# A change to a kernel

A Trainium2 kernel in Tile. Each change is traced through the code before it is run; then its result is given, and at the end why.

## The inputs

From the reference program:

~~~python
D_MODEL = 1024
BATCH = 1
SEQ = 128
DEPTH = 4
DEC_BATCH = 1
DEC_SEQ = 256
PAST_LEN = 128
GRID_W = 64
N_MIXERS = 3
N_SSD_LAYERS = (DEPTH + 2) // 3
N_CONV_LAYERS = (DEPTH + 1) // 3
N_DIFF_LAYERS = DEPTH // 3
SSM_D_INNER = 2 * D_MODEL
SSM_HEAD_DIM = 64
SSM_HEADS = SSM_D_INNER // SSM_HEAD_DIM
SSM_GROUPS = 8
SSM_STATE = 128
SSM_CONV = 3
SSM_CHUNK = 128
SSM_CONV_DIM = SSM_D_INNER + 2 * SSM_GROUPS * SSM_STATE
SSM_IN_DIM = SSM_D_INNER + SSM_CONV_DIM + 2 * SSM_HEADS
SHORT_CONV = 3
DIFF_HEAD_DIM = 64
DIFF_HEADS = D_MODEL // (2 * DIFF_HEAD_DIM)
Q_BLOCK = 128
ROPE_THETA = 10000.0
ROT_PAIRS_PER_AXIS = DIFF_HEAD_DIM // 4
FFN_DIM = 2816
FFN_CONV = 3
NORM_EPS = 1e-6
kernel_name = 'hybrid_diffusion_ssd_conv_diffattn_step'
~~~

The reference program's inputs, by name, type and shape:

~~~text
x_prompt: float32 [1, 128, 1024]
x_sample: float32 [1, 256, 1024]
state_ssm: float32 [1, 2, 2, 32, 64, 128]
cache_k: float32 [1, 1, 128, 16, 64]
cache_v: float32 [1, 1, 128, 8, 128]
c: float32 [1, 1024]
c_ctx: float32 [1024]
w_mod: float32 [4, 1024, 6144]
b_mod: float32 [4, 6144]
norm_g: float32 [4, 4, 1024]
ssd_w_in: float32 [2, 1024, 6208]
ssd_conv_w: float32 [2, 3, 4096]
ssd_conv_b: float32 [2, 4096]
ssd_dt_bias: float32 [2, 2, 32]
ssd_a_log: float32 [2, 2, 32]
ssd_d: float32 [2, 32]
ssd_norm_g: float32 [2, 2048]
ssd_w_out: float32 [2, 2048, 1024]
sc_w_in: float32 [1, 1024, 3072]
sc_conv_w: float32 [1, 3, 1024]
sc_w_out: float32 [1, 1024, 1024]
da_w_qkv: float32 [1, 1024, 3072]
da_lambda: float32 [1, 4, 64]
da_subln_g: float32 [1, 128]
da_w_out: float32 [1, 1024, 1024]
ffn_w_up: float32 [4, 1024, 5632]
ffn_conv_w: float32 [4, 3, 5632]
ffn_w_down: float32 [4, 2816, 1024]
~~~

## The kernel

This version passes the check below. Parts that the changes do not touch are left out, as marked.

~~~python
import math
from itertools import chain
from contextlib import ExitStack, contextmanager
import numpy as np
import concourse.bass as bass
import concourse.tile as tile
from concourse import mybir
F32 = mybir.dt.float32
F32R = mybir.dt.float32r
I32 = mybir.dt.int32
AF = mybir.ActivationFunctionType
ALU = mybir.AluOpType
AX = mybir.AxisListType
PSUM = bass.MemoryType.PSUM
DRAM = bass.MemoryType.DRAM
P = 128
D = 1024
KB = D // P
T = 384
NT = 3
DEPTH = 4
FFN = 2816
NF = FFN // P
DI = 2048
H = 32
HP = 64
G = 8
EPS = 1e-6
TOK = [(0, 128), (128, 128), (256, 128)]
COND = [0, 1, 1]
WR = 4
WS = 4
WM = 1
RB = 7
LATE = 6
HB = 2
PACE = (24, 31, 32, 37)
CB = 9
class Net:
    def __init__(self, ctx, tc, d, layers):
        self.tc, self.nc, self.d, self.layers = tc, tc.nc, d, layers
        pool = lambda name, bufs=1, **kw: ctx.enter_context(tc.tile_pool(name=name, bufs=bufs, **kw))
# ... lines 43 to 50 left out
        self.pm = pool("pm", 1, space=PSUM)
        self.V, self.S, self.GP, self.PE = self.nc.vector, self.nc.scalar, self.nc.gpsimd, self.nc.tensor
        self.consts()
    def load(self, out, src):
        self.nc.sync.dma_start(out, src)
    def psum(self, tag="mm"):
        return self.ps.tile([P, 512], F32, tag=tag, name=tag, bufs=self.banks[tag])
    @contextmanager
    def banked(self, **banks):
        with self.tc.tile_pool(name="ps", bufs=1, space=PSUM, reuse_waits="tile") as ps:
            self.ps, self.banks = ps, banks
            yield
    def consts(self):
        d, cp = self.d, self.cp
        def c(name, shape, src):
            t = cp.tile(shape, F32, name=name)
            self.load(t, src)
            return t
        self.mhalf = cp.tile([P, 1], F32, name="mhalf")
# ... lines 70 to 72 left out
        self.brow = cp.tile([P, 2, 512], F32, name="brow")
        self.V.memset(self.brow, 0.0)
        self.S.activation(self.sil, self.sil, AF.Silu)
    def consts2(self):
        d, cp = self.d, self.cp
        self.ident = cp.tile([P, P], F32, name="ident")
        self.load(self.ident, d["tri"][:, 0, :])
        raw = self.wp.tile([P, 1024], F32, tag="wr", name="tri", bufs=WR)
        tri = raw[:, :5 * P].rearrange("p (i q) -> p i q", i=5)
        self.load(tri, d["tri"][:, 1:6, :])
        trr = cp.tile([P, 5, P], F32R, name="trr")
# ... lines 84 to 86 left out
        self.ones1 = cp.tile([P, 1], F32, name="ones1")
        self.V.memset(self.ones1, 1.0)
    def tokens(self, lo, hi):
        d = self.d
        for t in range(lo, hi):
            xt = self.xp.tile([P, D], F32, name=f"x{t}")
            self.load(xt, d["x_prompt"] if t == 0 else d["x_sample"][(t - 1) * P:t * P, :])
            self.x.append(xt)
    def cm_chunks(self, src, nblk, m=P):
        per = max(1, 1024 // (nblk * m))
        return [(src[:, k * nblk * m:min(k + per, KB) * nblk * m], min(per, KB - k) * nblk * m) for k in range(0, KB, per)]
    def tm_chunks(self, src, nk):
        return [(src[hf, :, k * 512:(k + 2) * 512], 1024) for hf in range(2) for k in range(0, nk, 2)]
    def plan(self, l):
# ... lines 101 to 120 left out
    def ahead(self):
        while len(self.raws) < min(len(self.wplan), self.wpos + WS + WR - 1):
            src, m = self.wplan[len(self.raws)]
            raw = self.wp.tile([P, 1024], F32, tag="wr", name="wr", bufs=WR)
            self.load(raw[:, :m], src)
            self.raws.append(raw)
        while len(self.parts) < min(self.limit, self.wpos + WS):
            m = self.wplan[len(self.parts)][1]
            raw = self.raws[len(self.parts)]
            hi = self.wp.tile([P, 1024], F32R, tag="wh", name="wh", bufs=WS)
            lo = self.wp.tile([P, 1024], F32R, tag="wl", name="wl", bufs=WS)
# ... lines 132 to 134 left out
    def weights(self, n):
        self.ahead()
        assert self.wplan[self.wpos][1] == n
        self.wpos += 1
        return self.parts[self.wpos - 1]
    def mod_units(self, l):
        d = self.d
        res = self.modres[l] = {"done": set()}
        res["cm"] = self.mp.tile([P, 3, 4, 4, 2], F32, name=f"cm{l}")
        gd = res["gd"] = self.dp.tile([2, 2, D], F32, name=f"gd{l}")
        def load(s, kb):
            pool, tag, bufs = self.modbuf()
            raw = pool.tile([P, 2, 1024], F32, tag=tag, name=tag, bufs=bufs)
            self.load(raw, d["w_mod"][l, s, kb])
            return raw, tag
        def unit(s, kb, raws):
            if kb == 0:
                res["ps"] = self.pm.tile([P, 512], F32, tag="mod", name="modps")
                for j in range(4):
                    self.load(self.brow[32 * j:32 * j + 2], d["mrow"][l, s, j])
            acc = res["ps"]
            for j in range(4):
                self.PE.matmul(acc[32 * j:32 * j + 32, :], self.sil[:, kb, :],
                               raws[:, j // 2, (j % 2) * 512:(j % 2 + 1) * 512],
                               start=kb == 0, stop=kb == KB - 1, tile_position=(0, 32 * j))
            if kb == KB - 1:
                self.mod_finish(l, s, acc, res, gd)
        return [(lambda s=s, kb=kb: load(s, kb), lambda raw, s=s, kb=kb: unit(s, kb, raw)) for s in range(3) for kb in range(KB)]
    def mod_finish(self, l, s, acc, res, gd):
        R, scale = self.brow[:, 0, :], self.brow[:, 1, :]
        self.V.scalar_tensor_tensor(R, acc, self.addone[:, s:s + 1], R, op0=ALU.add, op1=ALU.add)
        self.V.tensor_tensor(R, R, scale, op=ALU.mult)
        tr = self.pt.tile([P, 4, P], F32, tag="tp", name="tp")
        for b in range(4):
            self.PE.transpose(tr[:, b, :], R[:, b * P:(b + 1) * P], self.ident)
        self.V.tensor_copy(res["cm"][:, s], tr.rearrange("p b (j c) -> p b j c", j=4)[:, :, :, 0:2])
        res["done"].add(s)
        for gate, j in ((0, 0), (0, 1)) if s == 1 else ((1, 2), (1, 3)) if s == 2 else ():
            self.nc.sync.dma_start(gd[gate, :, (j % 2) * 512:(j % 2 + 1) * 512], R[32 * j:32 * j + 2, :])
    def ab(self, l, which, kb, c):
        cm = self.modres[l]["cm"]
        b, hf = kb % 4, kb // 4
        if which == 0:
            A, B = cm[:, 0, b, 2 + hf, c:c + 1], cm[:, 0, b, hf, c:c + 1]
        else:
            A, B = cm[:, 2, b, hf, c:c + 1], cm[:, 1, b, 2 + hf, c:c + 1]
        return A, B
    def gates(self, l, gate):
        self.need(l, gate + 1)
        gt = []
        for c in range(2):
            g = self.op.tile([P, D], F32, tag=f"gate{c}", name="gate")
            self.load(g, self.modres[l]["gd"][gate, c, :].partition_broadcast(P))
            gt.append(g)
        return gt
    def modbuf(self):
        held = [tag for _, tag in self.modraw]
        for pool, tag, bufs in ((self.wp, "wm", WM), (self.op, "wx", self.room)):
            if held.count(tag) < bufs:
                return pool, tag, bufs
    def stock(self, n=99):
        while len(self.modraw) < min(WM + self.room, len(self.filler), n):
            self.modraw.append(self.filler[len(self.modraw)][0]())
    def fill(self, n, stock=99):
        for _ in range(n):
            if self.filler:
                self.stock(stock)
                self.filler.pop(0)[1](self.modraw.pop(0)[0])
    def pace(self, phase, n, of):
        lo, hi = self.goal[phase]
        self.fill(lo + (hi - lo) * n // of - (24 * len(self.layers) - len(self.filler)))
    def need(self, l, s):
        while s not in self.modres[l]["done"]:
            self.fill(1)
    def new_h(self):
        hh = [self.hp.tile([P, 4, T], F32R, name=f"hh{i}") for i in range(2)]
        hl = [self.hp.tile([P, 4, T], F32R, name=f"hl{i}") for i in range(2)]
        self.hh = [hh[k // 4][:, k % 4, :] for k in range(KB)]
        self.hl = [hl[k // 4][:, k % 4, :] for k in range(KB)]
        self._h4 = hh, hl
    def sums(self, src):
        s2 = self.sm.tile([P, 1], F32, tag="s2", name="s2", bufs=10)
        jk = self.op.tile([P, 512], mybir.dt.bfloat16, tag="jk", name="jk", bufs=1)
        self.S.activation(jk, src, AF.Square, scale=D ** -0.5, accum_out=s2)
        return s2
    def rstd(self, sa, sb, eps=EPS):
        m = self.sm.tile([P, 1], F32, tag="m", name="m")
        n = self.sm.tile([P, 1], F32, tag="n", name="n")
        r = self.sm.tile([P, 1], F32, tag="r", name="r")
        self.GP.tensor_scalar(m, sa, 1.0, eps, op0=ALU.mult, op1=ALU.add)
        self.GP.tensor_scalar(n, sb, 1.0, m, op0=ALU.mult, op1=ALU.add)
        self.GP.tensor_tensor(r, n, self.mhalf, op=ALU.pow)
        return r
    def halves(self, a):
        return [a[:, hf * 512:(hf + 1) * 512] for hf in range(2)]
    def normed(self, t, ss):
        r = self.rstd(*ss)
        xn = self.op.tile([P, D], F32, tag="xn", name="xn", bufs=2)
        (x0, x1), (n0, n1) = self.halves(self.x[t]), self.halves(xn)
        self.V.tensor_scalar(n0, x0, r, None, op0=ALU.mult)
        self.S.activation(n1, x1, AF.Copy, scale=r)
        return xn
    def turned(self, xn, banks=0):
        out = []
        for hf in range(2):
            tr = self.pt.tile([P, 4, P], F32, tag="tp", name="tp") if hf >= banks else self.psum().rearrange("p (b q) -> p b q", b=4)
            for b in range(4):
                self.PE.transpose(tr[:, b, :], xn[:, (hf * 4 + b) * P:(hf * 4 + b + 1) * P], self.ident)
            out.append(tr)
        return out
    def modulated(self, l, which, t, trs):
        o, n = TOK[t]
        hh, hl = self._h4
        for hf, tr in enumerate(trs):
            h32 = self.op.tile([P, 4, P], F32, tag="h32", name="h32", bufs=self.hbufs)
            for b in range(4):
                A, B = self.ab(l, which, hf * 4 + b, COND[t])
                if b == 3:
                    self.V.tensor_scalar(h32[:, b, :], tr[:, b, :], A, B, op0=ALU.mult, op1=ALU.add)
                else:
                    self.S.activation(h32[:, b, :], tr[:, b, :], AF.Identity, scale=A, bias=B)
            hi, lo = hh[hf][:, :, o:o + n], hl[hf][:, :, o:o + n]
            self.V.tensor_copy(hi, h32)
            (self.GP if hf == 1 and t < 2 else self.V).tensor_tensor(lo, h32, hi.bitcast(F32), op=ALU.subtract)
    def gated(self, t, hf, acc, gt, parts):
        tmp = self.op.tile([P, 512], F32, tag=f"rt{hf}", name="rt", bufs=3 - hf)
        s2 = self.sums(acc)
        self.V.tensor_tensor(tmp, acc, self.halves(gt[COND[t]])[hf], op=ALU.mult)
        parts[t, hf] = tmp, s2
    def residual(self, t, parts, eps=EPS):
        r = self.rstd(parts[t, 0][1], parts[t, 1][1], eps)
        out = []
        for hf, xs in enumerate(self.halves(self.x[t])):
            self.V.scalar_tensor_tensor(xs, parts[t, hf][0], r, xs, op0=ALU.mult, op1=ALU.add)
            out.append(self.sums(xs))
        return out
    def cm_block(self, chunks, nblk, b, m=P, tag="mm"):
        acc = self.psum(tag)[:, :T]
        ops = []
        for k0, nk, hi, lo in chunks:
            for k in range(nk):
                o = (k * nblk + b) * m
                ops += [(hi[:, o:o + m], self.hh[k0 + k]), (hi[:, o:o + m], self.hl[k0 + k]), (lo[:, o:o + m], self.hh[k0 + k])]
        for n, (w, h) in enumerate(ops):
            self.PE.matmul(acc[:m], w, h, start=n == 0, stop=n == len(ops) - 1)
        return acc
    def cm_weights(self, nblk, m=P):
        per = max(1, 1024 // (nblk * m))
        out = []
        for k in range(0, KB, per):
            nk = min(per, KB - k)
            out.append((k, nk) + tuple(self.weights(nk * nblk * m)))
        return out
    def tm_out(self, *args, room, **kw):
        with self.tc.tile_pool(name="out", bufs=1, reuse_waits="tile") as self.op:
            self.room, self.hbufs = room, HB
            self.stock()
            self._tm_out(*args, **kw)
            self.room = 0
    def _tm_out(self, l, gate, nk, prep, eps=None, then=None):
        self.goal["turn"] = self.goal["mid"] if gate == 0 else self.goal["end"]
        self.need(l, gate + 1)
        parts = {}
        self.limit = self.wpos + nk
        for hf in range(2):
            tags = ["yp", "yp", "mm"] if hf == 1 and "yp" in self.banks else ["mm"] * NT
            acc = [self.psum(g) for g in tags]
            n0 = nk - LATE if hf else nk
# ... lines 303 to 305 left out
            for k, t in order:
                while len(gs) < min(nk, k + 3):
                    gs.append(prep(len(gs)))
                if k // 2 == len(ws):
                    ws.append(self.weights(1024))
                hi, lo = self.halves(ws[k // 2][0])[k % 2], self.halves(ws[k // 2][1])[k % 2]
                gh, gl = gs[k]
                o, n = TOK[t]
                for i, (g, w) in enumerate(((gh, hi), (gh, lo), (gl, hi))):
                    self.PE.matmul(acc[t], g[:, o:o + n], w, start=k == 0 and i == 0, stop=k == nk - 1 and i == 2)
                if hf == 1 and k == nk - 1:
                    self.gated(t, 1, acc[t], gt, parts)
                    ss = self.residual(t, parts, EPS if eps is None else eps[t])
                    then(t, ss)
                    self.pace("turn", t + 1, NT)
# ... lines 321 to 323 left out
                    self.gated(t, 0, acc[t], gt, parts)
        self.limit = len(self.wplan)
        self.ahead()
    def conv(self, src, cw):
        t = self.cpool.tile([P, T], F32, tag="c", name="cv", bufs=self.cbufs)
        self.S.activation(t, src, AF.Copy, scale=cw[:, 1:2])
        for o, n in ((0, 128), (128, 256)):
            self.V.scalar_tensor_tensor(t[:, o + 1:o + n], src[:, o:o + n - 1], cw[:, 0:1], t[:, o + 1:o + n],
                                        op0=ALU.mult, op1=ALU.add)
            self.V.scalar_tensor_tensor(t[:, o:o + n - 1], src[:, o + 1:o + n], cw[:, 2:3], t[:, o:o + n - 1],
                                        op0=ALU.mult, op1=ALU.add)
        return t
    def split(self, src, hi, lo):
        self.S.activation(hi, src, AF.Copy)
        self.V.tensor_sub(lo, src, hi.bitcast(F32))
    def run(self):
        tc = self.tc
# ... lines 341 to 348 left out
        with tc.tile_pool(name="in", bufs=1, reuse_waits="tile") as self.op, self.banked(mm=5):
# ... lines 350 to 356 left out
            for t in range(NT):
                ss = [self.sums(x) for x in self.halves(self.x[t])]
                trs.append(self.turned(self.normed(t, ss), 2 if t < 2 else 1))
            self.new_h()
            for t in range(NT):
                self.modulated(l0, 0, t, trs[t])
            self.ahead()
        for n, l in enumerate(self.layers):
            nxt = self.layers[n + 1] if n + 1 < len(self.layers) else None
            marks = [8 if n == 0 else 24 * n + 16] + [24 * n + m for m in PACE]
            self.goal = dict(zip(("mix", "mid", "ffn", "end"), zip(marks, marks[1:])))
            def norm(t, ss, l, which):
                if t == 0:
                    self.new_h()
                for s in (which, 2 * which):
                    self.need(l, s)
                self.modulated(l, which, t, self.turned(self.normed(t, ss), 2 if t == 1 else 0))
            def mid(t, ss, l=l):
                norm(t, ss, l, 1)
            def end(t, ss, nxt=nxt):
                if nxt is None:
                    y = self.d["y_prompt"] if t == 0 else self.d["y_sample"][(t - 1) * P:t * P, :]
                    for dst, src in zip(self.halves(y), self.halves(self.x[t])):
                        self.nc.sync.dma_start(dst, src)
                else:
                    norm(t, ss, nxt, 0)
            with tc.tile_pool(name=f"mix{l}", bufs=1, reuse_waits="tile") as pl, self.banked(**({"mm": 5} if l % 3 == 1 else {"mm": 3, "yp": 2})):
                (self.ssd, self.short, self.attn)[l % 3](l, pl, mid)
            with tc.tile_pool(name=f"ffn{l}", bufs=1, reuse_waits="tile") as pl, self.banked(mm=5):
                self.ffn(l, pl, end)
    def ffn(self, l, pl, then):
        d = self.d
        cw = pl.tile([P, 2 * NF, 3], F32, name="fcw")
        self.load(cw, d["ffn_conv"][l])
        g = [pl.tile([P, T], F32, name=f"fg{i}") for i in range(NF)]
        with self.tc.tile_pool(name=f"up{l}", bufs=1, reuse_waits="tile") as self.cpool:
            self.cbufs = 7
            for i in range(NF):
                ch = self.cm_weights(2)
                pg = self.cm_block(ch, 2, 0)
                pv = self.cm_block(ch, 2, 1)
                tg = self.conv(pg, cw[:, i])
                tv = self.conv(pv, cw[:, NF + i])
                self.S.activation(tg, tg, AF.Silu)
                self.V.tensor_tensor(g[i], tg, tv, op=ALU.mult)
                self.pace("ffn", i + 1, NF)
        def prep(k):
            hi = pl.tile([P, T], F32R, tag="gh", name="gh", bufs=RB)
            lo = pl.tile([P, T], F32R, tag="gl", name="gl", bufs=RB)
            self.split(g[k], hi, lo)
            return hi, lo
        self.tm_out(l, 1, NF, prep, then=then, room=1)
    def short(self, l, pl, then):
        d = self.d
        cw = pl.tile([P, KB, 3], F32, name="scw")
        self.load(cw, d["sc_conv"])
        hi = [pl.tile([P, T], F32R, name=f"sgh{i}") for i in range(KB)]
        lo = [pl.tile([P, T], F32R, name=f"sgl{i}") for i in range(KB)]
        self.cpool, self.cbufs = pl, 7
        for i in range(KB):
# ... lines 417 to 420 left out
            cg = self.cpool.tile([P, T], F32, tag="c", name="cg", bufs=self.cbufs)
            self.S.activation(cg, pc, AF.Copy)
            self.V.tensor_tensor(cg, pu, cg, op=ALU.mult)
            t = self.conv(cg, cw[:, i])
            self.V.tensor_tensor(t, pb, t, op=ALU.mult)
            self.split(t, hi[i], lo[i])
            self.pace("mix", i + 1, KB)
        self.tm_out(l, 0, KB, lambda k: (hi[k], lo[k]), then=then, room=4)
    def ssd(self, l, pl, then):
        d, V, S, GP, PE = self.d, self.V, self.S, self.GP, self.PE
        j = l // 3
        cw = pl.tile([P, G, 4, 4], F32, name="cw")
        self.load(cw, d["ssd_conv"][j])
        dn = pl.tile([P, G, 2, 2], F32, name="dn")
        self.load(dn, d["ssd_dn"][j])
        y = [pl.tile([P, T], F32, name=f"y{i}") for i in range(2 * G)]
        ssq = pl.tile([P, T], F32, name="ssq")
        with self.tc.tile_pool(name=f"core{l}", bufs=1, reuse_waits="tile") as self.cpool:
            self.cbufs = CB
            self.ssd_core(l, j, self.cpool, cw, dn, y, ssq)
        sp = self.pt.tile([P, 512], F32, tag="tp", name="sps")
        for t in range(NT):
            PE.matmul(sp[:, t:t + 1], ssq[:, t * P:(t + 1) * P], self.ones1, start=True, stop=True)
        ep = pl.tile([P, NT], F32, name="ep")
        V.tensor_scalar(ep, sp[:, :NT], EPS / DI, EPS * EPS, op0=ALU.mult, op1=ALU.add)
        eps = [ep[:, t:t + 1] for t in range(NT)]
        with self.tc.tile_pool(name=f"yhl{l}", bufs=1, reuse_waits="tile") as yp:
            def prep(k):
                hi = yp.tile([P, T], F32R, tag="yh", name="yh", bufs=RB)
                lo = yp.tile([P, T], F32R, tag="yl", name="yl", bufs=RB)
                g = dn[:, k // 2, k % 2, 1:2]
                S.activation(hi, y[k], AF.Copy, scale=g)
                V.scalar_tensor_tensor(lo, y[k], g, hi.bitcast(F32), op0=ALU.mult, op1=ALU.subtract)
                return hi, lo
            self.tm_out(l, 0, 16, prep, eps=eps, then=then, room=1)
    def steps(self, j, keep, pl, between):
        d, V, S, GP, PE = self.d, self.V, self.S, self.GP, self.PE
        prm = pl.tile([P, 2, 64], F32, name="prm")
        self.load(prm[:, 0], d["ssd_dt_bias"][j].partition_broadcast(P))
        self.load(prm[:, 1], d["ssd_a_log"][j].partition_broadcast(P))
        na = pl.tile([P, 64], F32, name="na")
        wh, wl = self.weights(512)
        ps = self.cm_block([(0, KB, wh, wl)], 1, 0, 64)
        raw = pl.tile([64, T], F32, name="dtr")
        V.tensor_copy(raw, ps[:64])
        tr = self.pt.tile([P, 4, P], F32, tag="tp", name="tp")
        for t in range(NT):
            PE.transpose(tr[:, t, :64], raw[:, t * P:(t + 1) * P], self.ident[:64, :64])
        dt = keep.tile([P, NT, 64], F32, name="dt")
        tmp = lambda nm: self.cpool.tile([P, T], F32, tag="c", name=nm, bufs=self.cbufs)[:, :192].rearrange("p (t m) -> p t m", t=NT)
        u, z, q = tmp("dtu"), tmp("dtz"), tmp("dtq")
        bc = lambda a: a[:, None, :].to_broadcast([P, NT, 64])
        V.tensor_tensor(dt, tr[:, :NT, :64], bc(prm[:, 0]), op=ALU.add)
        V.scalar_tensor_tensor(u, dt, -1.0, dt, op0=ALU.mult, op1=ALU.max)
        S.activation(u, u, AF.Exp, scale=-1.0)
        S.activation(na, prm[:, 1], AF.Exp)
        V.tensor_scalar(z, u, 2.0, None, op0=ALU.add)
        V.reciprocal(z, z)
        V.tensor_tensor(z, z, u, op=ALU.mult)
        V.tensor_tensor(u, z, z, op=ALU.mult)
        V.tensor_scalar(q, u, 1.0 / 17, None, op0=ALU.mult)
        for k in (15, 13, 11, 9, 7, 5, 3):
            V.scalar_tensor_tensor(q, q, 1.0 / k, u, op0=ALU.add, op1=ALU.mult)
        V.scalar_tensor_tensor(z, q, 1.0, z, op0=ALU.add, op1=ALU.mult)
        V.tensor_scalar(dt, dt, 0.0, None, op0=ALU.max)
        V.scalar_tensor_tensor(dt, z, 2.0, dt, op0=ALU.mult, op1=ALU.add)
        adt = tmp("adt")
        ah = pl.tile([P, NT, 64], F32R, name="ah")
        al = pl.tile([P, NT, 64], F32R, name="al")
        V.scalar_tensor_tensor(adt, dt, -1.0, bc(na), op0=ALU.mult, op1=ALU.mult)
        V.tensor_copy(ah, adt)
        V.tensor_sub(al, adt, ah.bitcast(F32))
        between()
        rows = pl.tile([64, T], F32, name="rows")
        for dr, tri in ((0, self.Ur), (1, self.Lr)):
            ps = self.pt.tile([P, 512], F32, tag="tp", name="cum")
            for t in range(NT):
                for n, a in enumerate((ah, al)):
                    PE.matmul(ps[:64, t * P:(t + 1) * P], a[:, t, :], tri, start=n == 0, stop=n == 1)
            V.tensor_copy(rows[32 * dr:32 * dr + 32], ps[32 * dr:32 * dr + 32, :T])
        gd = self.dp.tile([NT, 2, 32, P], F32, name=f"acs{j}")
        for dr in range(2):
            self.nc.sync.dma_start(gd[:, dr].rearrange("t h q -> h t q"), rows[32 * dr:32 * dr + 32].rearrange("h (t q) -> h t q", t=NT))
        acs = keep.tile([P, NT, 64], F32, name="acs")
        tr = self.pt.tile([P, 4, P], F32, tag="tp", name="tp")
        for t in range(NT):
            PE.transpose(tr[:, t, :64], rows[:, t * P:(t + 1) * P], self.ident[:64, :64])
        V.tensor_copy(acs, tr[:, :NT, :64])
        a2 = lambda a: a.rearrange("p t m -> p (t m)")
        tot = self.pt.tile([P, 512], F32, tag="tp", name="tot")
        for n, a in enumerate((ah, al)):
            PE.matmul(tot[:, :192], self.onesr, a2(a), start=n == 0, stop=n == 1)
        fin = self.pt.tile([P, 512], F32, tag="tp", name="fin")
        f3 = fin[:, :192].rearrange("p (t m) -> p t m", t=NT)
        for dr, tri in ((0, self.SLr), (1, self.SUr)):
            for n, a in enumerate((ah, al)):
                PE.matmul(f3[:, :, 32 * dr:32 * dr + 32], tri, a[:, :, 32 * dr:32 * dr + 32], start=n == 0, stop=n == 1)
        wdt = keep.tile([P, NT, 64], F32, name="wdt")
        dec = keep.tile([P, NT, 64], F32, name="dec")
        S.activation(wdt, f3, AF.Exp)
        S.activation(dec, tot[:, :192].rearrange("p (t m) -> p t m", t=NT), AF.Exp)
        V.tensor_tensor(wdt, wdt, dt, op=ALU.mult)
        return dt, acs, gd, wdt, dec
    def ssd_core(self, l, j, keep, cw, dn, y, ssq):
        d, V, S, GP, PE = self.d, self.V, self.S, self.GP, self.PE
        h4 = lambda a: a.rearrange("p (h e) -> p h e", h=4)
        def convs(g, pr, out, tag="mm"):
            ch = self.cm_weights(2)
            for b in range(2):
                ps = self.cm_block(ch, 2, b, tag=tag)
                w = cw[:, g, 2 * pr + b]
                t = self.conv(ps, w)
                S.activation(t, t, AF.Silu, bias=w[:, 3:4])
                out.append(t)
                yield
        def gate(sz):
            ch = self.cm_weights(2)
            for b in range(2):
                ps = self.cm_block(ch, 2, b)
                sz.append(pl.tile([P, T], F32, tag="sz", name="sz", bufs=2))
                S.activation(sz[b], ps, AF.Silu)
                yield
        def gated(g, sz):
            for b in range(2):
                yb = y[2 * g + b]
                V.tensor_tensor(yb, yb, sz[b], op=ALU.mult)
                if g == 0 and b == 0:
                    S.activation(ssq, yb, AF.Square)
                else:
                    sq = self.cpool.tile([P, T], F32, tag="c", name="sq", bufs=self.cbufs)
                    S.activation(sq, yb, AF.Square)
                    GP.tensor_tensor(ssq, ssq, sq, op=ALU.add)
        def scan(g, blocks):
            Bc, Cc, X0, X1 = blocks
            abs_, hin = [], []
            for t in range(NT):
                ab = pl.tile([P, 2, 512], F32, tag="ab", name="ab", bufs=3)
                self.load(ab, gd[t, :, 4 * g:4 * g + 4, :].rearrange("r h q -> r (h q)").partition_broadcast(P))
                abs_.append(ab)
            st = lambda nm: pl.tile([P, 256], F32, tag="st", name=nm, bufs=5)
            for dr in range(2):
                s = st("h0")
                self.load(s, d["state"][j, dr, :, g * 256:(g + 1) * 256])
                hin.append(s)
            xt = pl.tile([P, NT, 256], F32, tag="xt", name="xt", bufs=2)
            bt = pl.tile([P, NT, P], F32, tag="bt", name="bt")
            for src, dst in ((Bc, bt), (X0, xt[:, :, 0:128]), (X1, xt[:, :, 128:256])):
                tr = self.pt.tile([P, 4, P], F32, tag="tp", name="tp")
                for t in range(NT):
                    PE.transpose(tr[:, t, :], src[:, t * P:(t + 1) * P], self.ident)
                S.activation(dst, tr[:, 0:3, :], AF.Copy)
            cbp = self.pt.tile([P, 4, P], F32, tag="tp", name="cbp")
            for t in range(NT):
                PE.matmul(cbp[:, t, :], Bc[:, t * P:(t + 1) * P], Cc[:, t * P:(t + 1) * P], start=True, stop=True)
            cb = pl.tile([P, 2, NT, P], F32, tag="cb", name="cb")
            for i, m in ((0, self.U), (1, self.L)):
                V.tensor_tensor(cb[:, i], cbp[:, :NT], m[:, None, :].to_broadcast([P, NT, P]), op=ALU.mult)
            tt = lambda nm: pl.tile([P, 512], F32, tag="e", name=nm, bufs=9)
            def decay(t):
                per = lambda a, dr: a[:, t, dr * 32 + 4 * g:dr * 32 + 4 * g + 4, None].to_broadcast([P, 4, P])
                cbd = lambda i: cb[:, i, t, None, :].to_broadcast([P, 4, P])
                e, f, w, u = tt("e"), tt("f"), tt("w"), tt("u")
                GP.tensor_tensor(h4(e), h4(abs_[t][:, 1]), per(acs, 1), op=ALU.subtract)
                V.tensor_tensor(h4(f), h4(abs_[t][:, 0]), per(acs, 0), op=ALU.subtract)
                GP.tensor_tensor(h4(w), cbd(1), per(dt, 1), op=ALU.mult)
                V.tensor_tensor(e, f, e, op=ALU.min)
                S.activation(e, e, AF.Exp)
                GP.tensor_tensor(h4(u), cbd(0), per(dt, 0), op=ALU.mult)
                V.tensor_tensor(w, w, u, op=ALU.add)
                V.tensor_tensor(w, w, e, op=ALU.mult)
                mv = [(xt[:, t, :], w)]
                if t:
                    ce = abs_[t]
                    S.activation(ce, ce, AF.Exp)
                    c3 = ce.rearrange("p r (h q) -> p (r h) q", h=4)
                    V.tensor_tensor(c3, c3, Cc[:, None, t * P:(t + 1) * P].to_broadcast([P, 8, P]), op=ALU.mult)
                    mv += [(hst[t, dr], ce[:, dr]) for dr in range(2)]
                return mv
            def states(t_dr):
                ps = self.pt.tile([P, 512], F32, tag="tp", name="sp")
                for n, (t, dr) in enumerate(t_dr):
                    hs = dr * 32 + 4 * g
                    xw = pl.tile([P, 256], F32, tag="xw", name="xw", bufs=2)
                    GP.tensor_tensor(h4(xw), h4(xt[:, t, :]), wdt[:, t, hs:hs + 4, None].to_broadcast([P, 4, HP]), op=ALU.mult)
                    PE.matmul(ps[:, n * 256:(n + 1) * 256], bt[:, t, :], xw, start=True, stop=True)
                for n, (t, dr) in enumerate(t_dr):
                    hs = dr * 32 + 4 * g
                    sp = ps[:, n * 256:(n + 1) * 256]
                    s = st("s")
                    if t == 0:
                        S.activation(s, sp, AF.Copy)
                        self.nc.sync.dma_start(d["new_state"][j, dr, :, g * 256:(g + 1) * 256], s)
                    else:
                        GP.tensor_tensor(h4(s), h4(hin[dr]), dec[:, t, hs:hs + 4, None].to_broadcast([P, 4, HP]), op=ALU.mult)
                        V.tensor_tensor(s, sp, s, op=ALU.add)
                        new[dr] = s
            def out(t, mv):
                for n, (a, m) in enumerate(mv):
                    for b in range(2):
                        for i in range(2):
                            hh = 2 * b + i
                            PE.matmul(yp[b][64 * i:64 * i + 64, t * P:(t + 1) * P], a[:, hh * HP:(hh + 1) * HP],
                                      m[:, hh * P:(hh + 1) * P], start=n == 0, stop=n == len(mv) - 1, tile_position=(0, 64 * i))
            new, hst = {}, {}
            yield
            states(((1, 0), (2, 1)))
            hst.update({(1, 0): hin[0], (2, 0): new[0], (2, 1): hin[1], (1, 1): new[1]})
            mv0 = decay(0)
            yield
            states(((0, 0), (0, 1)))
            mv1 = decay(1)
            yp = [self.psum("yp") for _ in range(2)]
            out(0, mv0)
            mv2 = decay(2)
            yield
            out(1, mv1)
            yield
            out(2, mv2)
            for b, X in ((0, X0), (1, X1)):
                V.scalar_tensor_tensor(y[2 * g + b], X, dn[:, g, b, 0:1], yp[b][:, :T], op0=ALU.mult, op1=ALU.add)
            yield
        cur = []
        with self.tc.tile_pool(name=f"steps{l}", bufs=1, reuse_waits="tile") as sp:
            dt, acs, gd, wdt, dec = self.steps(j, keep, sp, lambda: list(convs(0, 0, cur)) + list(convs(0, 1, cur, "yp")))
        with self.tc.tile_pool(name=f"scan{l}", bufs=1, reuse_waits="tile") as pl:
            for g in range(G):
# ... lines 647 to 650 left out
                for _ in range(5):
                    next(core)
                    next(proj, None)
                for _ in proj:
                    pass
# ... lines 656 to 658 left out
    def attn(self, l, pl, then):
        oh = [pl.tile([P, 2, T], F32R, name=f"oh{i}") for i in range(4)]
        ol = [pl.tile([P, 2, T], F32R, name=f"ol{i}") for i in range(4)]
        with self.tc.tile_pool(name=f"heads{l}", bufs=1, reuse_waits="tile") as hp:
            self.attn_core(l, hp, oh, ol)
        self.tm_out(l, 0, KB, lambda k: (oh[k // 2][:, k % 2, :], ol[k // 2][:, k % 2, :]), then=then, room=4)
    def attn_core(self, l, pl, oh, ol):
        d, V, S, GP, PE = self.d, self.V, self.S, self.GP, self.PE
        lam_init = 0.8 - 0.6 * math.exp(-0.3 * l)
        cs = pl.tile([P, 2, 2, 64], F32, name="cs")
        self.load(cs, d["rot"])
        gs = pl.tile([P, 1], F32, name="gs")
        self.load(gs, d["da_subln"])
        V.tensor_scalar(gs, gs, 1.0 - lam_init, None, op0=ALU.mult)
        lp = pl.tile([P, 2, 2, HP], F32, name="lp")
        self.load(lp, d["da_lambda"].partition_broadcast(P))
        V.tensor_tensor(lp[:, :, 0, :], lp[:, :, 0, :], lp[:, :, 1, :], op=ALU.mult)
        nl = pl.tile([P, 3], F32, name="nl")
        V.tensor_reduce(nl[:, 0:2], lp[:, :, 0, :], axis=AX.X, op=ALU.add)
        S.activation(nl[:, 0:2], nl[:, 0:2], AF.Exp)
        V.tensor_scalar(nl[:, 2:3], nl[:, 1:2], nl[:, 0:1], -lam_init, op0=ALU.subtract, op1=ALU.add)
        neglam = nl[:, 2:3]
        def proj(n, out):
            qT = pl.tile([P, 2, T], F32, tag="qT", name="qT", bufs=2)
            kT = pl.tile([P, 2, 4 * P], F32, tag="kT", name="kT", bufs=2)
            vt = [pl.tile([P, 256], F32, tag=f"vt{t}", name=f"vt{t}", bufs=2) for t in range(NT + 1)]
            out += [qT, kT, vt]
            cols = slice(256 * n, 256 * n + 256)
            self.load(kT[:, :, P:2 * P], d["cache_k"][:, 2 * n:2 * n + 2, :])
            self.load(vt[3], d["cache_v"][:, cols])
            for part in range(3):
                acc = [self.psum() for _ in range(NT)]
                for c in range(2):
                    hi, lo = self.weights(1024)
                    for t in range(NT):
                        o, m = TOK[t]
                        for k in range(4 * c, 4 * c + 4):
                            ws = slice((k % 4) * 256, (k % 4 + 1) * 256)
                            for i, (h, w) in enumerate(((self.hh, hi), (self.hh, lo), (self.hl, hi))):
                                PE.matmul(acc[t][:, :256], h[k][:, o:o + m], w[:, ws], start=k == 0 and i == 0,
                                          stop=k == KB - 1 and i == 2)
                    if c == 0:
                        yield
                for t in range(NT):
                    a = acc[t][:, :256]
                    if part == 2:
                        S.activation(vt[t], a, AF.Copy)
                        if t == 0:
                            self.nc.sync.dma_start(d["new_v"][:, cols], vt[t])
                        continue
                    r = pl.tile([P, 256], F32, tag="rot", name="rot", bufs=4)
                    if t == 0:
                        S.activation(r, a, AF.Copy)
                        if part == 1:
                            self.nc.sync.dma_start(d["new_k"][:, cols], r)
                    else:
                        r2 = pl.tile([P, 256], F32, tag="rot2", name="rot2", bufs=2)
                        h4 = lambda a: a.rearrange("p (h e) -> p h e", h=4)
                        v4 = lambda a: a.rearrange("p (h a e) -> p h a e", h=4, a=2)
                        V.tensor_tensor(h4(r), h4(a), cs[:, t - 1, 0, None, :].to_broadcast([P, 4, HP]), op=ALU.mult)
                        for b in range(2):
                            V.tensor_tensor(v4(r2)[:, :, b, :], v4(a)[:, :, 1 - b, :],
                                            cs[:, t - 1, 1, None, 32 * b:32 * b + 32].to_broadcast([P, 4, 32]), op=ALU.mult)
                        GP.tensor_tensor(r, r, r2, op=ALU.add)
                    tr = self.pt.tile([P, 4, P], F32, tag="tp", name="tp")
                    for b in range(2):
                        PE.transpose(tr[:, b, :], r[:, b * P:(b + 1) * P], self.ident)
                    dst = qT[:, :, t * P:(t + 1) * P] if part == 0 else kT[:, :, (0, 2, 3)[t] * P:(0, 2, 3)[t] * P + P]
                    S.activation(dst, tr[:, 0:2, :], AF.Copy)
                yield
        def core(n, qT, kT, vt):
            def scores(t, dh):
                ks = slice(0, P) if t == 0 else slice(P, 4 * P)
                w = P if t == 0 else 3 * P
                st = pl.tile([P, 8], F32, tag="st", name="st", bufs=4)
                ps = []
                for e in range(2):
                    sp = self.psum("yp")[:, :w]
                    PE.matmul(sp, qT[64 * e:64 * e + 64, dh, t * P:(t + 1) * P], kT[64 * e:64 * e + 64, dh, ks], start=True, stop=True)
                    ps.append(sp)
                p = [pl.tile([P, 3 * P], F32, tag="p", name="p", bufs=6)[:, :w] for e in range(2)]
                for e in range(2):
                    V.tensor_reduce(st[:, e:e + 1], ps[e], axis=AX.X, op=ALU.max)
                    GP.tensor_scalar(st[:, 2 + e:3 + e], st[:, e:e + 1], -0.125, 0.0, op0=ALU.mult, op1=ALU.add)
                    S.activation(p[e], ps[e], AF.Exp, bias=st[:, 2 + e:3 + e], scale=0.125, accum_out=st[:, 4 + e:5 + e])
                V.reciprocal(st[:, 6:7], st[:, 5:6])
                GP.tensor_scalar(st[:, 7:8], st[:, 6:7], st[:, 4:5], neglam, op0=ALU.mult, op1=ALU.mult)
                V.scalar_tensor_tensor(p[0], p[1], st[:, 7:8], p[0], op0=ALU.mult, op1=ALU.add)
                return p[0], st
            def values(t, dh, on, p, st):
                nk = 1 if t == 0 else 3
                tr = self.pt.tile([P, 4, P], F32, tag="tp", name="tp")
                for k in range(nk):
                    PE.transpose(tr[:, k, :], p[:, k * P:(k + 1) * P], self.ident)
                at = pl.tile([P, 3, P], F32, tag="at", name="at", bufs=2)
                S.activation(at[:, :nk, :], tr[:, :nk, :], AF.Copy)
                o = tr[:, 3, :]
                for k in range(nk):
                    v = vt[0] if t == 0 else vt[(3, 1, 2)[k]]
                    PE.matmul(o, at[:, k, :], v[:, dh * P:(dh + 1) * P], start=k == 0, stop=k == nk - 1)
                jk = pl.tile([P, P], mybir.dt.bfloat16, tag="jk", name="jk", bufs=1)
                S.activation(jk, o, AF.Square, scale=P ** -0.5, accum_out=st[:, 0:1])
                GP.tensor_scalar(st[:, 1:2], st[:, 4:5], st[:, 4:5], EPS, op0=ALU.mult, op1=ALU.mult)
                GP.tensor_scalar(st[:, 2:3], st[:, 0:1], 1.0, st[:, 1:2], op0=ALU.mult, op1=ALU.add)
                GP.tensor_tensor(st[:, 3:4], st[:, 2:3], self.mhalf, op=ALU.pow)
                V.tensor_scalar(on[:, dh, :], o, st[:, 3:4], None, op0=ALU.mult)
            def heads(t, on):
                tr = self.pt.tile([P, 4, P], F32, tag="tp", name="tp")
                for dh in range(2):
                    PE.transpose(tr[:, dh, :], on[:, dh, :], self.ident)
                hi, lo = [a[n][:, :, t * P:(t + 1) * P] for a in (oh, ol)]
                S.activation(hi, tr[:, 0:2, :], AF.Copy, scale=gs)
                V.scalar_tensor_tensor(lo, tr[:, 0:2, :], gs, hi.bitcast(F32), op0=ALU.mult, op1=ALU.subtract)
            work = [(t, dh) for t in range(NT) for dh in range(2)]
            cur = scores(*work[0])
            for i, (t, dh) in enumerate(work):
                nxt = scores(*work[i + 1]) if i + 1 < len(work) else None
                if dh == 0:
                    on = pl.tile([P, 2, P], F32, tag="on", name="on", bufs=2)
# ... lines 778 to 785 left out
        for n in range(4):
            nxt = []
            pr = proj(n + 1, nxt) if n < 3 else iter(())
            for _ in core(n, *qkv):
                next(pr, None)
            for _ in pr:
                pass
            qkv = nxt
            self.pace("mix", n + 1, 4)
def build(tc, d, layers=range(DEPTH)):
    with ExitStack() as ctx:
        Net(ctx, tc, d, list(layers)).run()
def layouts(i):
    f = lambda a: np.ascontiguousarray(a, dtype=np.float32)
    o = {}
    o["x_prompt"] = f(i["x_prompt"][0])
# ... lines 802 to 842 left out
    cw = np.concatenate([i["ssd_conv_w"], i["ssd_conv_b"][:, None]], axis=1)
# ... lines 844 to 870 left out
OUTS = {"y_prompt": (P, D), "y_sample": (2 * P, D), "new_state": (2, 2, P, DI), "new_k": (P, D), "new_v": (P, D)}
def kernel(**inputs):
# ... lines 873 to 877 left out
    for name, a in arrays.items():
        d[name] = nc.dram_tensor(f"in_{name}", a.shape, F32, kind="ExternalInput").ap()
    for name, shape in OUTS.items():
        d[name] = nc.dram_tensor(f"out_{name}", shape, F32, kind="ExternalOutput").ap()
# ... lines 882 to 889 left out
~~~

## The check

Each version is built for the chip and then run in the instruction-level simulator with its race detector on. The run must end, and the outputs must be finite and agree with the reference within bounds. A version can fail by a data race, a semaphore race, a deadlock, NaN or inf, wrong values, a read of memory that it has not written, or a refusal by the build. The simulator fills memory that was never written with NaN and refuses most reads of bytes that still belong to an earlier tile. Tile gives a tile its slot at its first write; tiles of one tag take their slots in the order in which the code first writes them, while other ready work may be reordered; a deadlock over slots is found when the kernel is built.

## Change 1, to the kernel above

~~~diff
--- before.py
+++ after.py
@@ -16,7 +16,8 @@
 P = 128
 D = 1024
 KB = D // P
-T = 384
+GAP = 2
+T = 384 + GAP
 NT = 3
 DEPTH = 4
 FFN = 2816
@@ -26,7 +27,8 @@
 HP = 64
 G = 8
 EPS = 1e-6
-TOK = [(0, 128), (128, 128), (256, 128)]
+TOK = [(0, 128), (128 + GAP, 128), (256 + GAP, 128)]
+TS = [slice(o, o + m) for o, m in TOK]
 COND = [0, 1, 1]
 WR = 4
 WS = 4
@@ -209,6 +211,8 @@
     def new_h(self):
         hh = [self.hp.tile([P, 4, T], F32R, name=f"hh{i}") for i in range(2)]
         hl = [self.hp.tile([P, 4, T], F32R, name=f"hl{i}") for i in range(2)]
+        for a in hh + hl:
+            self.V.memset(a[:, :, P:P + GAP].bitcast(F32), 0.0)
         self.hh = [hh[k // 4][:, k % 4, :] for k in range(KB)]
         self.hl = [hl[k // 4][:, k % 4, :] for k in range(KB)]
         self._h4 = hh, hl
@@ -327,11 +331,8 @@
     def conv(self, src, cw):
         t = self.cpool.tile([P, T], F32, tag="c", name="cv", bufs=self.cbufs)
         self.S.activation(t, src, AF.Copy, scale=cw[:, 1:2])
-        for o, n in ((0, 128), (128, 256)):
-            self.V.scalar_tensor_tensor(t[:, o + 1:o + n], src[:, o:o + n - 1], cw[:, 0:1], t[:, o + 1:o + n],
-                                        op0=ALU.mult, op1=ALU.add)
-            self.V.scalar_tensor_tensor(t[:, o:o + n - 1], src[:, o + 1:o + n], cw[:, 2:3], t[:, o:o + n - 1],
-                                        op0=ALU.mult, op1=ALU.add)
+        self.V.scalar_tensor_tensor(t[:, 1:], src[:, :T - 1], cw[:, 0:1], t[:, 1:], op0=ALU.mult, op1=ALU.add)
+        self.V.scalar_tensor_tensor(t[:, :T - 1], src[:, 1:], cw[:, 2:3], t[:, :T - 1], op0=ALU.mult, op1=ALU.add)
         return t
     def split(self, src, hi, lo):
         self.S.activation(hi, src, AF.Copy)
@@ -366,8 +367,6 @@
             marks = [8 if n == 0 else 24 * n + 16] + [24 * n + m for m in PACE]
             self.goal = dict(zip(("mix", "mid", "ffn", "end"), zip(marks, marks[1:])))
             def norm(t, ss, l, which):
-                if t == 0:
-                    self.new_h()
                 for s in (which, 2 * which):
                     self.need(l, s)
                 self.modulated(l, which, t, self.turned(self.normed(t, ss), 2 if t == 1 else 0))
@@ -440,7 +439,7 @@
             self.ssd_core(l, j, self.cpool, cw, dn, y, ssq)
         sp = self.pt.tile([P, 512], F32, tag="tp", name="sps")
         for t in range(NT):
-            PE.matmul(sp[:, t:t + 1], ssq[:, t * P:(t + 1) * P], self.ones1, start=True, stop=True)
+            PE.matmul(sp[:, t:t + 1], ssq[:, TS[t]], self.ones1, start=True, stop=True)
         ep = pl.tile([P, NT], F32, name="ep")
         V.tensor_scalar(ep, sp[:, :NT], EPS / DI, EPS * EPS, op0=ALU.mult, op1=ALU.add)
         eps = [ep[:, t:t + 1] for t in range(NT)]
@@ -465,7 +464,7 @@
         V.tensor_copy(raw, ps[:64])
         tr = self.pt.tile([P, 4, P], F32, tag="tp", name="tp")
         for t in range(NT):
-            PE.transpose(tr[:, t, :64], raw[:, t * P:(t + 1) * P], self.ident[:64, :64])
+            PE.transpose(tr[:, t, :64], raw[:, TS[t]], self.ident[:64, :64])
         dt = keep.tile([P, NT, 64], F32, name="dt")
         tmp = lambda nm: self.cpool.tile([P, T], F32, tag="c", name=nm, bufs=self.cbufs)[:, :192].rearrange("p (t m) -> p t m", t=NT)
         u, z, q = tmp("dtu"), tmp("dtz"), tmp("dtq")
@@ -491,13 +490,13 @@
         V.tensor_copy(ah, adt)
         V.tensor_sub(al, adt, ah.bitcast(F32))
         between()
-        rows = pl.tile([64, T], F32, name="rows")
+        rows = pl.tile([64, NT * P], F32, name="rows")
         for dr, tri in ((0, self.Ur), (1, self.Lr)):
             ps = self.pt.tile([P, 512], F32, tag="tp", name="cum")
             for t in range(NT):
                 for n, a in enumerate((ah, al)):
                     PE.matmul(ps[:64, t * P:(t + 1) * P], a[:, t, :], tri, start=n == 0, stop=n == 1)
-            V.tensor_copy(rows[32 * dr:32 * dr + 32], ps[32 * dr:32 * dr + 32, :T])
+            V.tensor_copy(rows[32 * dr:32 * dr + 32], ps[32 * dr:32 * dr + 32, :NT * P])
         gd = self.dp.tile([NT, 2, 32, P], F32, name=f"acs{j}")
         for dr in range(2):
             self.nc.sync.dma_start(gd[:, dr].rearrange("t h q -> h t q"), rows[32 * dr:32 * dr + 32].rearrange("h (t q) -> h t q", t=NT))
@@ -567,33 +566,34 @@
             for src, dst in ((Bc, bt), (X0, xt[:, :, 0:128]), (X1, xt[:, :, 128:256])):
                 tr = self.pt.tile([P, 4, P], F32, tag="tp", name="tp")
                 for t in range(NT):
-                    PE.transpose(tr[:, t, :], src[:, t * P:(t + 1) * P], self.ident)
+                    PE.transpose(tr[:, t, :], src[:, TS[t]], self.ident)
                 S.activation(dst, tr[:, 0:3, :], AF.Copy)
             cbp = self.pt.tile([P, 4, P], F32, tag="tp", name="cbp")
             for t in range(NT):
-                PE.matmul(cbp[:, t, :], Bc[:, t * P:(t + 1) * P], Cc[:, t * P:(t + 1) * P], start=True, stop=True)
+                PE.matmul(cbp[:, t, :], Bc[:, TS[t]], Cc[:, TS[t]], start=True, stop=True)
             cb = pl.tile([P, 2, NT, P], F32, tag="cb", name="cb")
             for i, m in ((0, self.U), (1, self.L)):
                 V.tensor_tensor(cb[:, i], cbp[:, :NT], m[:, None, :].to_broadcast([P, NT, P]), op=ALU.mult)
-            tt = lambda nm: pl.tile([P, 512], F32, tag="e", name=nm, bufs=9)
+            tt = lambda nm: pl.tile([P, 512], F32, tag="e", name=nm, bufs=4)
             def decay(t):
                 per = lambda a, dr: a[:, t, dr * 32 + 4 * g:dr * 32 + 4 * g + 4, None].to_broadcast([P, 4, P])
-                cbd = lambda i: cb[:, i, t, None, :].to_broadcast([P, 4, P])
-                e, f, w, u = tt("e"), tt("f"), tt("w"), tt("u")
+                e, w = tt("e"), tt("w")
                 GP.tensor_tensor(h4(e), h4(abs_[t][:, 1]), per(acs, 1), op=ALU.subtract)
-                V.tensor_tensor(h4(f), h4(abs_[t][:, 0]), per(acs, 0), op=ALU.subtract)
-                GP.tensor_tensor(h4(w), cbd(1), per(dt, 1), op=ALU.mult)
-                V.tensor_tensor(e, f, e, op=ALU.min)
+                GP.tensor_tensor(h4(w), cb[:, 1, t, None, :].to_broadcast([P, 4, P]), per(dt, 1), op=ALU.mult)
+                for h in range(4):
+                    hs, sl = 4 * g + h, slice(h * P, (h + 1) * P)
+                    V.scalar_tensor_tensor(e[:, sl], abs_[t][:, 0, sl], acs[:, t, hs:hs + 1], e[:, sl], op0=ALU.subtract, op1=ALU.min)
                 S.activation(e, e, AF.Exp)
-                GP.tensor_tensor(h4(u), cbd(0), per(dt, 0), op=ALU.mult)
-                V.tensor_tensor(w, w, u, op=ALU.add)
+                for h in range(4):
+                    hs, sl = 4 * g + h, slice(h * P, (h + 1) * P)
+                    V.scalar_tensor_tensor(w[:, sl], cb[:, 0, t, :], dt[:, t, hs:hs + 1], w[:, sl], op0=ALU.mult, op1=ALU.add)
                 V.tensor_tensor(w, w, e, op=ALU.mult)
                 mv = [(xt[:, t, :], w)]
                 if t:
                     ce = abs_[t]
                     S.activation(ce, ce, AF.Exp)
                     c3 = ce.rearrange("p r (h q) -> p (r h) q", h=4)
-                    V.tensor_tensor(c3, c3, Cc[:, None, t * P:(t + 1) * P].to_broadcast([P, 8, P]), op=ALU.mult)
+                    V.tensor_tensor(c3, c3, Cc[:, None, TS[t]].to_broadcast([P, 8, P]), op=ALU.mult)
                     mv += [(hst[t, dr], ce[:, dr]) for dr in range(2)]
                 return mv
             def states(t_dr):
@@ -619,7 +619,7 @@
                     for b in range(2):
                         for i in range(2):
                             hh = 2 * b + i
-                            PE.matmul(yp[b][64 * i:64 * i + 64, t * P:(t + 1) * P], a[:, hh * HP:(hh + 1) * HP],
+                            PE.matmul(yp[b][64 * i:64 * i + 64, TS[t]], a[:, hh * HP:(hh + 1) * HP],
                                       m[:, hh * P:(hh + 1) * P], start=n == 0, stop=n == len(mv) - 1, tile_position=(0, 64 * i))
             new, hst = {}, {}
             yield
@@ -630,6 +630,8 @@
             states(((0, 0), (0, 1)))
             mv1 = decay(1)
             yp = [self.psum("yp") for _ in range(2)]
+            for b in range(2):
+                V.memset(yp[b][:, P:P + GAP], 0.0)
             out(0, mv0)
             mv2 = decay(2)
             yield
@@ -679,7 +681,7 @@
         V.tensor_scalar(nl[:, 2:3], nl[:, 1:2], nl[:, 0:1], -lam_init, op0=ALU.subtract, op1=ALU.add)
         neglam = nl[:, 2:3]
         def proj(n, out):
-            qT = pl.tile([P, 2, T], F32, tag="qT", name="qT", bufs=2)
+            qT = pl.tile([P, 2, NT * P], F32, tag="qT", name="qT", bufs=2)
             kT = pl.tile([P, 2, 4 * P], F32, tag="kT", name="kT", bufs=2)
             vt = [pl.tile([P, 256], F32, tag=f"vt{t}", name=f"vt{t}", bufs=2) for t in range(NT + 1)]
             out += [qT, kT, vt]
@@ -766,7 +768,7 @@
                 tr = self.pt.tile([P, 4, P], F32, tag="tp", name="tp")
                 for dh in range(2):
                     PE.transpose(tr[:, dh, :], on[:, dh, :], self.ident)
-                hi, lo = [a[n][:, :, t * P:(t + 1) * P] for a in (oh, ol)]
+                hi, lo = [a[n][:, :, TS[t]] for a in (oh, ol)]
                 S.activation(hi, tr[:, 0:2, :], AF.Copy, scale=gs)
                 V.scalar_tensor_tensor(lo, tr[:, 0:2, :], gs, hi.bitcast(F32), op0=ALU.mult, op1=ALU.subtract)
             work = [(t, dh) for t in range(NT) for dh in range(2)]
~~~

### Trace

1. The hunks, in order.
- `T` becomes 386 with `GAP = 2`: every `[P, T]` tile and the PSUM view `[:, :T]` widen.
- `TOK` offsets become 0, 130, 258; `TS` is 0:128, 130:258, 258:386.
- `new_h`: VectorE memsets columns 128:130 of `hh`, `hl` through an F32 bitcast.
- `conv`: two whole-row taps replace four per-sequence taps.
- `norm`: `new_h` is no longer called, so one set of `hh`/`hl` lasts the whole kernel.
- `ssd`, `steps`: `ssq` and `raw` are read at `TS`; `rows` stays 384 wide.
- `scan`: transposes and `cbp` use `TS`; tag "e" goes from 9 to 4 slots; `decay` keeps only `e` and `w`; `Cc` uses `TS`.
- `out` writes `yp` at `TS`; the `yp` gap columns are memset.
- `attn_core`: `qT` stays 384 wide; `oh`/`ol` are written at `TS`.

2. Are the gap columns of `hh`/`hl` written before they are read? `cm_block` streams all 386 columns of `self.hh[k]`. The memset covers 128:130 on all four sub-blocks of all four tiles. `modulated` writes 0:128, 130:258 and 258:386, so the row is complete. With a single `new_h`, the zeros persist. The output is 386 fp32, 1544 bytes, inside one bank. The gap columns of the accumulator are weights times zero, hence 0.

3. Does the reuse of `hh` overwrite data still needed? `norm` runs from `then` inside `_tm_out`. The `prep` operands there are `g`, `sgh`/`sgl`, `y` or `oh`/`ol`, never `hh`. All `cm_block` and `proj` reads of `hh` are traced earlier, and Tile tracks write-after-read on the same tile. `self._h4` still names the first tiles. The order holds.

4. Operand legality of the memset. It writes an F32 view of an F32R tile that later feeds a matmul as F32R. The start offset is 128 elements, 4-byte aligned. Whether the build demands an F32R-typed writer for such bytes, the Trainium skill does not say; this stays an open risk of refusal. The `yp` memset is a 4-byte VectorE write to PSUM, which is legal.

5. Does `conv` keep the sequences apart? Column 127 takes `src[128]`, and column 130 takes `src[129]`; both must be zero. Columns 257 and 258 are neighbours within the sample sequence, as 255 and 256 were. In `ffn` and `convs`, `src` is a `cm_block` result, zero in the gap. In `short`, `cg = pu * pc`, zero in the gap if both come from `cm_block`; lines 417 to 420 are left out. Output column 128 receives `src[127]*cw2`... corrected: the tap `t[:, 1:] += src[:, :T-1]*cw0` gives column 128 `src[127]*cw0`, and column 129 gets `src[130]*cw2`. Both are finite and never feed a second `conv`. `tm_out` reads only `g[:, o:o + n]`.

6. The `yp` gap. `yp[b][:, :T]` is read by the final `scalar_tensor_tensor`; `out` writes only `TS` columns and the memset writes 128:130. `out(0)` starts with `start=True`. The Trainium skill, "PSUM — Partial Sum Buffer", states that such a matmul clears the written-bits of the bank and quadrants, not the data, so the zeros survive. The groups for t = 0, 1, 2 run one after another, so no start clears an open group in its quadrant: `i` picks partitions 0:64 or 64:128, `b` picks the bank. Memset and matmul on one bank are two engines within one tile, which Tile serialises. The gap of `y`, `sz` and `ssq` is finite, and the matmul with `self.ones1` reads `ssq` at `TS` only.

7. The arithmetic of `decay`. Old: `e = min(abs0 - acs0, abs1 - acs1)`. New: `(abs_[t][:, 0, sl] - acs[:, t, hs]) min e`, with `hs = 4g + h` the direction-0 column; g = 7, h = 3 gives 31. Old `w = cb1*dt1 + cb0*dt0`; new `(cb[:, 0, t, :] * dt[:, t, hs]) + w`. The values are the same. All inputs start at partition 0. `ce = abs_[t]` is overwritten after these reads.

8. Do four "e" slots suffice? First writes run in the order e0, w0, e1, w1, e2, w2. e0, w0, e1, w1 take the four slots. e2 needs a release: e0 is last read by `V.tensor_tensor(w, w, e)` in `decay(0)`, which needs nothing later. w2 needs a second: e1 is freed at the end of `decay(1)`. The next group's e0 and w0 may take the slots of w0 and w1, freed by `out(0)` and `out(1)`; its e1 may take e2 or w2. Those matmuls need the `yp` banks, two slots, released by the previous group's final VectorE reads. For g = 0 the earlier "yp" tiles from `convs(0, 1, cur, "yp")` are released by `conv`. No cycle forms.

9. `steps`. `raw` is `[64, 386]`, copied from `ps[:64]` of width 386, and transposed at `TS`. `rows` and the copy are both 384 wide, and the `t=NT` rearrange divides. `tmp` uses `[:, :192]` only. `qT` is written and read at `t * P`, while `proj` reads `h[k][:, o:o + m]` at `TOK`. These agree.

10. `oh`/`ol` are `[P, 2, 386]`; `heads` writes `TS` columns only, so 128:130 is never written. Is it read? `prep` returns `oh[k // 2][:, k % 2, :]` as a view, and the matmul takes `g[:, o:o + n]` with o = 0, 130, 258. The gap is not touched. In `short` and `ffn`, `split` reads whole rows of `t` and `g[k]`, which are fully written.

11. Space. Each `[P, T]` tile grows by 8 bytes before padding, at most 32 with it; the `ffn` phase holds about 22 + 14 + 7 + 16 rows, under 2 KiB. The scan pool loses five 2 KiB slots. The pools in `__init__` are left out, so the total cannot be formed; the `ffn` and `short` phases get no saving, which leaves a small risk. PSUM tiles stay one bank each.

12. Alignment of new slices. Offsets 130 and 258 elements are 520 and 1032 bytes, multiples of 4 and of the 8-byte PSUM line. The F32R moving width 386 is even. The Trainium skill, "SBUF — State Buffer", asks for element-size alignment, which these meet.

13. Weighing. No printed line gives an unwritten read, a slot cycle or changed values. The riskiest new access is the read of the gap columns of `hh`/`hl` and `yp`, closed by the two memsets. The open risks are a refusal over the bitcast memset of an F32R tile and SBUF growth. The forecast is a pass.

Verdict before the run: it passes the check (chance of passing: 66 in 100).

### Result

The version passed the check. It also gave the right result on a Trainium2 chip.

## Why change 1 passed

A near version read memory that it had not written, or went out of bounds:

~~~text
RuntimeError: Attempt to read data for psum tensor yp_782 (id: 28) accessed memory that's potentially conflicting with
  - yp_517 (line 59, 
~~~

From that version to this one:

~~~diff
--- before.py
+++ after.py
@@ -631,4 +631,6 @@
             mv1 = decay(1)
             yp = [self.psum("yp") for _ in range(2)]
+            for b in range(2):
+                V.memset(yp[b][:, P:P + GAP], 0.0)
             out(0, mv0)
             mv2 = decay(2)
~~~

The rule comes from the simulator's check: bytes of a reused slot that a tile never wrote still belong to the earlier tile that wrote them, and most reads of them are refused.

With `T = 386`, `out` writes `yp[b][64 * i:64 * i + 64, TS[t]]`, that is columns 0:128, 130:258 and 258:386. The last `scalar_tensor_tensor` of `scan` reads `yp[b][:, :T]`, including 128:130. In the original kernel the same read was safe because three 128-column writes covered all 384 columns.

`V.memset(yp[b][:, P:P + GAP], 0.0)` fills the hole. The Trainium skill, "PSUM — Partial Sum Buffer", states that a first matmul clears written-bits, not data, so the zeros survive `start=n == 0`.

The near version lacks only this memset. Its message shows a read of `yp_782` meeting bytes of `yp_517`. The earlier tile is likely a "yp" accumulator from `convs(0, 1, cur, "yp")`, which writes all 386 columns. On a chip the stale gap would likely be harmless, since `ssq` is read at `TS` and the `tm_out` matmuls at `TOK` (not run).

The other gap, in `hh`/`hl`, is zeroed by the memset in `new_h`. It stays zero because `modulated` writes only `TOK` columns, which keeps `conv` from mixing the prompt and the sample.

The trace in hindsight. Step 6 decided it: it matched the read `yp[b][:, :T]` against the `TS` writes and closed columns 128:130 with the memset, the line the near version lacks. Step 2 closed the `hh`/`hl` gap. 

The result settles two doubts: the build accepts the F32 bitcast memset of an F32R tile (step 4), and SBUF still fits (step 11). It also confirms that four "e" slots form no cycle.

Step 5 rested on left-out lines of `short`, and step 11 on the pools in `__init__`. Step 8 guessed which slot each tile takes and rested on left-out lines of the scan loop.

To carry over. When padding columns are inserted into a layout, list every read that spans the full width and find, for each tile including PSUM accumulators in reused slots, the instruction that writes the padding under that tile's name.
